# A change to a kernel

A Trainium2 kernel in raw Bass. Each change is traced through the code before it is run; then its result is given, and at the end why.

## The inputs

From the reference program:

~~~python
D_MODEL = 1024
BATCH = 1
SEQ = 256
DEPTH = 2
N_MIXERS = 2
N_NSA_LAYERS = (DEPTH + N_MIXERS - 1) // N_MIXERS
N_SSD_LAYERS = DEPTH // N_MIXERS
NSA_HEADS = 16
NSA_HEAD_DIM = 64
NSA_KV_GROUPS = 4
NSA_HEADS_PER_GROUP = NSA_HEADS // NSA_KV_GROUPS
COMP_BLOCK = 32
COMP_STRIDE = 16
COMP_HIDDEN = 256
SEL_BLOCK = 64
N_SELECT = 16
N_LOCAL_BLOCKS = 2
WINDOW = 512
N_BRANCHES = 3
WIN_Q_BLOCK = 128
SEL_Q_BLOCK = 16
NSA_Q_DIM = NSA_HEADS * NSA_HEAD_DIM
NSA_KV_DIM = NSA_KV_GROUPS * NSA_HEAD_DIM
NSA_PROJ_DIM = NSA_Q_DIM + 2 * N_BRANCHES * NSA_KV_DIM + NSA_HEADS * N_BRANCHES
SSD_EXPAND = 2
SSD_D_INNER = SSD_EXPAND * D_MODEL
SSD_HEAD_DIM = 64
SSD_HEADS = SSD_D_INNER // SSD_HEAD_DIM
SSD_GROUPS = 4
SSD_STATE = 128
SSD_CONV = 4
SSD_CHUNK = 128
SSD_CONV_DIM = SSD_D_INNER + 2 * SSD_GROUPS * SSD_STATE
SSD_PROJ_DIM = SSD_D_INNER + SSD_CONV_DIM + SSD_HEADS
FFN_HIDDEN = 2816
FFN_CONV = 3
RMS_EPS = 1e-6
NEG_INF = -1e30
SEL_FORCE = 1e9
DEPTH_2 = 1
CHUNK = 64
def setup_inputs(seed=0):
    out = dict(first_inputs(seed))
    for name, value in second_inputs(seed + 1).items():
        if name != "x":
            out[name + "_2"] = value
    return out
def setup_inputs(seed=0):
    import zlib
    import numpy as np
    out = dict(_drawn_inputs(seed))
    spreads = {}
    factors = {'ssd_conv_b': 2.93,
     'ssd_d': 3.053,
     'mem_norm_2': 35.19,
     'norm_pre_mix_2': 3.568,
     'norm_post_mix_2': 6.568,
     'norm_pre_ffn_2': 14.532,
     'norm_post_ffn_2': 91.483,
     'gdn_out_norm_2': 75.183}
    for name, (base, spread) in spreads.items():
        noise = np.random.default_rng([zlib.crc32(name.encode()), seed]).standard_normal(out[name].shape)
        drawn = base * np.exp(spread * noise) if base else spread * noise
        out[name] = __import__('jax').numpy.asarray(drawn.astype(out[name].dtype))
    for name, factor in factors.items():
        out[name] = (out[name] * factor).astype(out[name].dtype)
    return out
~~~

## The kernel

This version passes the check below. Parts that the changes do not touch are left out, as marked.

~~~python
import numpy as np
import concourse.bass as bass
from concourse import mybir
from contextlib import ExitStack
PROJ = [(hp, n) for hp in range(4) for n in range(4 - hp // 2)] + [(2, 3), (3, 3)]
def _plan():
    p = []
    def add(name, k0, nk, *cols):
        p.append((name, k0, nk, cols))
    def nsa_kv(i):
        add("nsa_in", 0, 8, (1024 + 256 * i, 256))
    for i in range(4):
# ... lines 13 to 111 left out
    def up(self, sem, *event, by=1):
        self.n[sem] = self.n.get(sem, 0) + by
        self.made[(sem, *event)] = self.n[sem]
        return self.handles(sem), by
    def at(self, sem, *event):
        return self.handles(sem), self.made.get((sem, *event), 1)
# ... lines 118 to 120 left out
    def then_inc(self, sem, by):
        return self
    def wait_ge(self, sem, value):
        return self
# ... lines 125 to 131 left out
    def wait_ge(self, sem, value):
        if self.seen.get(id(sem), 0) < value:
            self.seen[id(sem)] = value
            self.e.wait_ge(sem, value)
# ... lines 136 to 158 left out
class Split:
    def __init__(self, piece, ends):
        self.piece, self.ends, self.p = piece, ends, 0
    def one(self):
        if self.p < self.ends[-1]:
            self.piece(self.p)
            self.p += 1
    def to(self, chunk):
        while self.p < self.ends[min(chunk, len(self.ends) - 1)]:
            self.one()
def walk(order, streams, split):
    for c in order:
        if c == "T":
            split.one()
# ... lines 173 to 177 left out
def run(steps):
    for _ in steps:
        pass
PW, NRAW, NHL, AHEAD = 1024, 3, 4, 3
def build(nc, wall, x_d, mem_d, cols_d, rows_d, masks_d, neg_d, out_d):
# ... lines 183 to 186 left out
    ACTF = mybir.ActivationFunctionType
# ... lines 188 to 197 left out
    ENDS = np.cumsum([-(-n // PW) for n in sizes]).tolist()
    root = ExitStack()
    with root:
# ... lines 201 to 208 left out
        def up(sem, *event, by=1):
            return counts[0].up(sem, *event, by=by)
        def at(sem, *event):
            return counts[0].at(sem, *event)
# ... lines 213 to 217 left out
        banks = [root.enter_context(nc.psum_tensor(f"bank{i}", [128, 512], f32)) for i in range(8)]
# ... lines 219 to 231 left out
        xT = [sb([128, 8, 256], f32r, name="xT") for _ in range(2)]
# ... lines 233 to 235 left out
        xs = sb([128, 1024], name="xs")
        grow2 = sb([128, 1024], name="grow2")
        gains = (grow, grow2)
        ident, tri, tri64, blk64 = (masks[:, 128 * i:128 * i + 128] for i in range(4))
# ... lines 240 to 283 left out
        oT = [[x[:, :, 128 * t:128 * t + 128] for x in xT] for t in range(2)]
# ... lines 285 to 313 left out
        xde = xs[:, 0:512]
        y1 = xs[:, 512:1024]
# ... lines 316 to 350 left out
        DT = xs[:, :].rearrange("p (h t n) -> p h t n", h=8, t=2)
# ... lines 352 to 365 left out
        def wof(i):
            return [w[i % NHL][:, 0:sizes[i]].rearrange("p (k n) -> p k n", k=plan[i][2]) for w in (whi, wlo)]
        def low_on(i):
            return "pool.low" if i in POOL_LOW else "dve.low"
        def sp_load(e, i):
            if i >= NRAW:
                j = i - NRAW
                e.wait_ge(*at("act.high", ENDS[j] - 1))
                e.wait_ge(*at(low_on(j), ENDS[j] - 1))
            src = wall[offs[i]:offs[i] + 128 * sizes[i]].rearrange("(p n) -> p n", p=128)
            e.dma_start(raw[i % NRAW][:, 0:sizes[i]], src).then_inc(*up(f"raw{i % NRAW}", i, by=16))
        def act_high(e, p):
# ... lines 378 to 381 left out
            e.activation(whi[i % NHL][:, o:o + w], raw[i % NRAW][:, o:o + w], ACTF.Copy).then_inc(*up("act.high", p))
        def dve_low(e, p):
# ... lines 384 to 386 left out
            e.wait_ge(*at("act.high", p))
            e.tensor_tensor(wlo[i % NHL][:, o:o + w], raw[i % NRAW][:, o:o + w], whi[i % NHL][:, o:o + w],
                            SUB).then_inc(*up("dve.low", p))
        def pool_low(e, p):
# ... lines 391 to 393 left out
            e.wait_ge(*at("act.high", p))
            e.tensor_tensor(wlo[i % NHL][:, o:o + w], raw[i % NRAW][:, o:o + w], whi[i % NHL][:, o:o + w],
                            SUB).then_inc(*up("pool.low", p))
        def pe_three(e, out, a, b, start, stop):
            e.matmul(out, a[1], b[0], start=start, stop=False)
            e.matmul(out, a[0], b[1], start=False, stop=False)
            return e.matmul(out, a[0], b[0], start=False, stop=stop)
        def pe_ready(e, i):
            e.wait_ge(*at(low_on(i), ENDS[i] - 1))
        def pe_fm(e, i, bank, layer=None):
            pe_ready(e, i)
            w = wof(i)
            for m in range(2):
                for k in range(8):
                    if layer is not None and m == 0 and k % 4 == 0:
                        pe_input(e, layer, 1, k // 4)
                    t = pe_three(e, banks[bank][:, 256 * m:256 * m + 256], [v[:, k, 128 * m:128 * m + 128] for v in w],
                                 [x[:, k, :] for x in xT], k == 0, k == 7)
                if m == 0:
                    yield
            t.then_inc(*up("pe.proj", i))
        def pe_tm(e, i, bank, n, layer=None):
            pe_ready(e, i)
            w = wof(i)
            for s in range(2):
                if layer is not None:
                    pe_input(e, layer, s, 1)
                for k in range(8):
                    t = pe_three(e, banks[bank][:, 256 * s:256 * s + n], [x[:, k, 128 * s:128 * s + 128] for x in xT],
# ... lines 423 to 426 left out
        def pe_few(e, i, bank, n, layer=None):
            pe_ready(e, i)
            w = wof(i)
            for k in range(8):
                if layer is not None and k % 4 == 0:
                    pe_input(e, layer, 1, k // 4)
                r = pe_three(e, banks[bank][0:n, 0:256], [v[:, k, :] for v in w], [x[:, k, :] for x in xT], k == 0, k == 7)
            r.then_inc(*up("pe.proj", i))
        def pe_few_turn(e, src, bank, n):
            for t in range(2):
                r = e.matmul(banks[bank][:, 256 * t:256 * t + n], src[0:n, 128 * t:128 * t + 128], masks[0:n, 0:n],
                             start=True, stop=True)
            return r
        def pe_down(e, t, i, src, ks, base, start, stop, k0=0):
            pe_ready(e, i)
            w = wof(i)
            for n in range(2):
                for kk in range(2):
                    k = ks[kk]
                    d = pe_three(e, banks[base + n][:, :], [a[:, k, 128 * t:128 * t + 128] for a in src],
# ... lines 447 to 449 left out
            d.then_inc(*(up("pe.proj", i) if t else up("pe.proj", i, "first")))
        def act_gain(e, i, name):
            e.dma_start(gains[i][:, :], rowsrc(name)).then_inc(*up(f"gain{i}", name, by=16))
        def xs_of(k, t):
            return xs1 if t and k != 4 else xs
# ... lines 455 to 467 left out
        def dve_add_norm(e, a, t, gain, done):
            rv = rr[:, 2 * t:2 * t + 1]
            mp = halves(xs1 if t else xs)
# ... lines 471 to 495 left out
        def act_norm_sums(e, k, t, src, ready):
            if "act.norm" in counts[0].n:
                e.wait_ge(*last("act.norm"))
            for n in range(2):
                e.wait_ge(*at(*ready[n]))
                e.activation(sqj[:, 512 * n:512 * n + 512], src[:, 512 * n:512 * n + 512], ACTF.Square, scale=1.0 / 32,
# ... lines 502 to 509 left out
        def dve_norm_gain(e, k, t, n, src, gain, ready, turned=None):
# ... lines 511 to 514 left out
            e.tensor_tensor(halves(xs_of(k, t))[n], halves(src)[n], grow2[:, 512 * n:512 * n + 512], MUL).then_inc(
                *up("dve.norm", "y", k, t, n))
        def dve_norm_scale(e, k, t):
            e.wait_ge(*at("pool.norm", "sum", k, t))
            for n, v in enumerate(halves(xs_of(k, t))):
                e.wait_ge(*at("dve.norm", "y", k, t, n))
                e.tensor_scalar(v, v, rr[:, 2 * t + 1:2 * t + 2], None, MUL).then_inc(*up("dve.norm", "xs", k, t, n))
        def dve_norm(e, k, t, src, gain, ready, turned=None):
            dve_norm_gain(e, k, t, 0, src, gain, ready, turned)
            dve_norm_sums(e, k, t)
            dve_norm_gain(e, k, t, 1, src, gain, ready, turned)
# ... lines 526 to 528 left out
        def pe_norm_turn(e, k, t):
            for n in range(2):
                e.wait_ge(*at("dve.norm", "xs", k, t, n))
                for j in range(4):
                    c = 4 * n + j
                    r = e.transpose(tl(turn_bank(k, t, n), j), tl(xs_of(k, t), c), ident)
# ... lines 535 to 537 left out
        def act_norm_high(e, k, t, ns=range(2)):
            for n in ns:
                e.wait_ge(*at("pe.norm", k, t, n))
                e.activation(xT[0][:, 4 * n:4 * n + 4, 128 * t:128 * t + 128], four(turn_bank(k, t, n)),
                             ACTF.Copy).then_inc(*up("act.norm", "high", k, t, n))
        def dve_norm_low(e, k, t, ns=range(2)):
            for n in ns:
                hi, lo = [x[:, 4 * n:4 * n + 4, 128 * t:128 * t + 128] for x in xT]
                e.wait_ge(*at("act.norm", "high", k, t, n))
                e.tensor_tensor(lo, four(turn_bank(k, t, n)), hi, SUB).then_inc(*up("dve.norm", "low", k, t, n))
        def pe_input(e, k, t, n):
            e.wait_ge(*at("dve.norm", "low", k, t, n))
        def hready(a, t):
            return [("dve.norm", "h", a, t, n) for n in range(2)]
        def act_boundary(e, split, a, k, done, upto, early=0):
            for t in range(2):
                act_add_norm(e, a, t, done[t])
                for _ in range(early * t):
                    split.one()
                act_norm_sums(e, k, t, h[:, t, :], hready(a, t))
                if not early * t:
                    split.one()
                act_norm_high(e, k, t)
            split.to(upto)
        def dve_boundary(e, split, a, k, gain, gain2, done, upto, early=0, late=0):
            for t in range(2):
                if t:
                    for _ in range(early):
                        split.one()
                dve_add_norm(e, a, t, gain, done[t])
                dve_norm(e, k, t, h[:, t, :], gain2, hready(a, t))
                for _ in range(late * t):
                    split.one()
                dve_norm_low(e, k, t)
            split.to(upto)
# ... lines 573 to 576 left out
        def pe_busy(e, bank, n):
            for _ in range(n):
                e.matmul(banks[bank][:, 0:350], identb[:, :], negb[:, 0:350], start=True, stop=True)
        def pe_boundary(e, k, a=None):
            pe_norm_turn(e, k, 0)
# ... lines 582 to 602 stand in the diff
                            e.wait_ge(*at("dve.ffn", "tap", f, j - 4, s, 2, 1))
                        elif s == 0:
# ... lines 605 to 611 stand in the diff
                if mid:
                    mid(g)
                for t in range(2):
                    for j in held:
                        e.wait_ge(*at("dve.ffn", "low", f, j))
                        pe_down(e, t, c + j, gT, (2 * j, 2 * j + 1), 2 * t, j == 0, j == 10)
        def act_tap(e, f, j, s, dst):
            b = banks[ffn_banks(j)[s]][:, :].rearrange("p (m n) -> p m n", m=2)
            d = dst[:, :].rearrange("p (m n) -> p m n", m=2)
            e.wait_ge(*at("pe.proj", F_UP[f] + 2 * j + s))
# ... lines 622 to 627 left out
        def dve_tap(e, f, j, s, dst):
            b = banks[ffn_banks(j)[s]][:, :].rearrange("p (m n) -> p m n", m=2)
            d = dst[:, :].rearrange("p (m n) -> p m n", m=2)
# ... lines 631 to 636 left out
                    e.scalar_tensor_tensor(d[:, m, z:256], b[:, m, 0:256 - z], col(CONV[f], c + 2 - z), d[:, m, z:256], MUL,
                                           ADD).then_inc(*up("dve.ffn", "tap", f, j, s, z, m))
        def act_ffn(e, split, f, mid=None):
# ... lines 640 to 646 stand in the diff
                if CONV[f]:
                    act_tap(e, f, j, 1, cg[u])
                    e.wait_ge(*at("dve.ffn", "tap", f, j, 1, 2, 1))
# ... lines 650 to 657 left out
                e.activation(f2(gT[0][:, 2 * j:2 * j + 2, :]), pr[u][:, :], ACTF.Copy).then_inc(
                    *up("act.ffn", "high", f, j))
            for g, held in enumerate(down_groups()):
                if mid:
                    mid(g)
                for n, j in enumerate(held):
                    split.to(F_DOWN[f] + j + min(AHEAD, NHL - 1 - n))
        def dve_ffn(e, split, f, mid=None):
            c = F_UP[f]
            for j in range(11):
                u = j % 2
                split.to(c + 2 * j + AHEAD)
                if CONV[f]:
                    dve_tap(e, f, j, 0, cv[u])
                split.to(c + 2 * j + 1 + AHEAD)
# ... lines 673 to 684 left out
                e.wait_ge(*at("act.ffn", "high", f, j))
                e.tensor_tensor(f2(gT[1][:, 2 * j:2 * j + 2, :]), pr[u][:, :], f2(gT[0][:, 2 * j:2 * j + 2, :]),
                                SUB).then_inc(*up("dve.ffn", "low", f, j))
            for g, held in enumerate(down_groups()):
                if mid:
                    mid(g)
                for n, j in enumerate(held):
                    split.to(F_DOWN[f] + j + min(AHEAD, NHL - 1 - n))
        def ffn_done(f):
            return [(F_DOWN[f] + 10, "first"), (F_DOWN[f] + 10,)]
        C_OUT = at_mat["nsa_out"]
# ... lines 696 to 709 left out
        def pe_first(e):
            w = wof(0)
            out = [banks[0][:, 256 * m:256 * m + 256] for m in range(2)]
            for n in range(2):
                e.wait_ge(*at("act.high", n))
                for t in range(2):
                    e.wait_ge(*at("act.norm", "high", 0, t, n))
                for m in range(2):
                    for k in range(4 * n, 4 * n + 4):
                        e.matmul(out[m], w[0][:, k, 128 * m:128 * m + 128], xT[0][:, k, :], start=(m, k) == (0, 0), stop=False)
            for n in range(2):
                e.wait_ge(*at("dve.low", n))
                pe_input(e, 0, 1, n)
                for m in range(2):
                    for k in range(4 * n, 4 * n + 4):
                        e.matmul(out[m], w[1][:, k, 128 * m:128 * m + 128], xT[0][:, k, :], start=False, stop=False)
                        r = e.matmul(out[m], w[0][:, k, 128 * m:128 * m + 128], xT[1][:, k, :], start=False,
                                     stop=(m, k) == (1, 7))
            r.then_inc(*up("pe.proj", 0))
        def pe_nsa_in(e):
            pe_first(e)
            run(pe_fm(e, 1, 1))
            run(pe_fm(e, 2, 2))
            run(pe_tm(e, 3, 3, 256))
            e.wait_ge(*at("dve.norm", "low", 0, 0, 0))
            pe_few(e, 4, 4, 48)
            for c4 in range(2):
                e.wait_ge(*at("dve.nsa", "tx", c4))
                q = pe_fm(e, QC[c4], QB[c4])
# ... lines 739 to 742 left out
                run(q)
        def act_nsa_in(e, split):
            for kv in range(2):
                split.to(kv + AHEAD)
                act_shift(e, kv)
            split.to(4 + AHEAD)
            e.wait_ge(*at("pe.proj", 4))
            e.activation(aP[0][0:48, 0:256], banks[4][0:48, 0:256], ACTF.Sigmoid).then_inc(*up("act.nsa", "sigmoid"))
            for c4 in range(2):
                split.to(5 + c4 + AHEAD)
                if c4 == 0:
                    e.wait_ge(*at("pe.nsa", "gates"))
                    e.activation(gates[:, :, :].rearrange("p t (b h) -> p t b h", b=3),
                                 banks[4][:, :].rearrange("p (t n) -> p t n", t=2)[:, :, 0:48].rearrange(
                                     "p t (h b) -> p t b h", b=3), ACTF.Copy).then_inc(*up("act.nsa", "gates"))
                act_q(e, c4)
        def act_q(e, c4):
            e.wait_ge(*at("pe.proj", QC[c4]))
            e.activation(f2(qT[:, 2 * c4:2 * c4 + 2, :]), banks[QB[c4]][:, :], ACTF.Copy, scale=0.125).then_inc(
# ... lines 762 to 770 left out
        def dve_nsa_in(e, split):
            for kv in range(2):
                split.to(kv + AHEAD)
                e.wait_ge(*at("pe.proj", kv))
                e.tensor_copy(Tx[:, 512 * kv:512 * kv + 512], banks[kv][:, :]).then_inc(*up("dve.nsa", "tx", kv))
            split.to(2 + AHEAD)
            dve_k(e, 0)
            split.to(3 + AHEAD)
            dve_v(e, 0)
            split.to(6 + AHEAD)
# ... lines 781 to 866 left out
        def pe_turn(e, n):
            k, W = heads_of(n)
            e.wait_ge(*at("dve.att", "scale", n))
            for kb in range(W // 128):
                for i in range(k):
                    r = e.transpose(tl(wbank(n), kb * k + i), tl(aP[place(n)], i * (W // 128) + kb), ident)
            r.then_inc(*up("pe.att", "turn", n))
        def act_turned(e, n):
            if copies(n) == "act.att":
# ... lines 876 to 878 left out
                e.activation(aPT[n % NPT][:, :], wbank(n)[:, :], ACTF.Copy).then_inc(*up("act.att", "turned", n))
# ... lines 880 to 909 left out
        def act_close(e, t):
            e.wait_ge(*at("pe.proj", KV[1][0] + 1))
            for a in range(2):
                e.wait_ge(*at("pe.att", "close", t, a))
                e.activation(oT[t][0][:, 4 * a:4 * a + 4, :], four(banks[6 + a]), ACTF.Copy).then_inc(
# ... lines 915 to 946 left out
        def pe_hidden(e, kv):
# ... lines 948 to 950 left out
            for c2 in range(2):
                yield
                i = C_CMP[kv] + c2
                pe_ready(e, i)
                w = wof(i)
# ... lines 956 to 958 left out
                for k in range(8):
                    j = 8 * c2 + k
                    r = pe_three(e, hb, [x[:, 60 * j:60 * j + 128] for x in X], [v[:, k, :] for v in w], j == 0, j == 15)
# ... lines 962 to 996 left out
        def act_hidden(e, kv):
# ... lines 998 to 1001 left out
            e.activation(X[0][:, 0:960], Xf, ACTF.Copy).then_inc(*up("act.cmp", "high", kv))
# ... lines 1003 to 1010 left out
            e.activation(hid[:, :], banks[0][0:60, 0:256], ACTF.Copy).then_inc(*up("act.cmp", "hid", kv))
# ... lines 1012 to 1020 left out
        def dve_hidden(e, kv):
# ... lines 1022 to 1027 left out
            e.wait_ge(*at("act.cmp", "high", kv))
# ... lines 1029 to 1051 left out
            if kv == 0:
                e.wait_ge(*at("pool.nsa", "kcz"))
                for par in range(2):
                    src = banks[0][64 * par:64 * par + 64, 0:60].rearrange("p (g c) -> p g c", g=4)[:, par::2, :]
                    e.tensor_copy(kcz[64 * par:64 * par + 64, par::2, :], src).then_inc(*up("dve.cmp", "kc", par))
# ... lines 1057 to 1061 left out
        def pool_hidden(e, kv):
# ... lines 1063 to 1068 left out
            for g in range(4):
                src = D2[kv][:, g, :].rearrange("p (c j e) -> p c j e", c=16, e=2)[:, :, :, 0]
                for hf in range(2):
                    r = e.tensor_tensor(xf[:, g, :, 8 * hf:8 * hf + 8], src[:, hf:hf + 15, :],
# ... lines 1073 to 1076 left out
        def pe_cmp_tile(e, t):
# ... lines 1078 to 1096 left out
            for a in range(2):
                r = e.transpose(banks[t][0:120, 128 * a:128 * a + 128], cp[:, t, 120 * a:120 * a + 120], ident)
# ... lines 1099 to 1101 left out
        def act_cmp_tile(e, t):
# ... lines 1103 to 1111 left out
            e.activation(cpT[:, t, :], banks[t][0:120, 0:256], ACTF.Copy).then_inc(*up("act.cmp", "turned", t))
# ... lines 1113 to 1224 left out
        def act_conv(e, sem, key, dst, bank, tile0, cname, stride, bias):
# ... lines 1226 to 1234 left out
        def dve_conv_tap(e, asem, sem, key, s, dst, bank, tile0, cname, stride):
# ... lines 1236 to 1244 left out
        def act_silu(e, asem, sem, key, dst, u):
            e.wait_ge(*at(sem, "tap", *key, 3, 1))
            e.activation(cvt[u], dst, ACTF.Tanh).then_inc(*up(asem, "tanh", *key))
        def dve_silu(e, asem, sem, key, dst, u):
            e.wait_ge(*at(asem, "tanh", *key))
            e.scalar_tensor_tensor(dst, cvt[u], 1.0, dst, ADD, MUL).then_inc(*up(sem, "silu", *key))
        def dve_soft_a(e, sem, dst, src, bias_row, n, sc):
            e.tensor_tensor(dst, src, bias_row.unsqueeze(1).to_broadcast([128, 2, n]), ADD).then_inc(*up(sem, "soft", 0))
            e.wait_ge(*last(sem))
            e.tensor_scalar(sc, dst, -1.0, None, MUL).then_inc(*up(sem, "soft", 1))
            e.wait_ge(*last(sem))
            e.tensor_tensor(sc, sc, dst, ALU.min).then_inc(*up(sem, "soft", 2))
# ... lines 1257 to 1261 left out
        def dve_soft_b(e, asem, sem, dst, sc):
            e.wait_ge(*at(asem, "soft", 1))
            e.scalar_tensor_tensor(dst, dst, 0.0, sc, ALU.max, ADD).then_inc(*up(sem, "soft", 3))
        C_S = at_mat["ssd_in"]
        C_DT = C_S + 1
        C_SO = at_mat["ssd_out"]
# ... lines 1268 to 1277 left out
        def pe_ssd_first(e):
# ... lines 1279 to 1284 left out
            for k in range(8):
                if k % 4 == 0:
                    e.wait_ge(*at("act.high", ENDS[C_S + 1] + k // 4))
# ... lines 1288 to 1295 left out
            pe_few_turn(e, xs, 3, 32).then_inc(*up("pe.ssd", "dt"))
# ... lines 1297 to 1311 left out
        def act_ssd_first(e, split):
# ... lines 1313 to 1315 left out
            e.activation(xs[0:32, 0:256], banks[3][0:32, 0:256], ACTF.Copy).then_inc(*up("act.ssd", "dt"))
# ... lines 1317 to 1321 left out
            e.activation(part[0], banks[7][0:96, 0:256], ACTF.Copy).then_inc(*up("act.ssd", "part", 0))
# ... lines 1323 to 1327 left out
            e.activation(part[1], rest[0], ACTF.Copy).then_inc(*up("act.ssd", "part", 1))
# ... lines 1329 to 1392 left out
        def act_ssd_conv(e, g, n):
            dst, bank, tiles = sconv(g, n)
# ... lines 1395 to 1419 left out
        def dve_ssd_conv(e, g, n):
            dst, bank, tiles = sconv(g, n)
# ... lines 1422 to 1428 left out
        def dve_z(e, g, i):
            dst = zs2[g % 2][:, :, 256 * i:256 * i + 256]
# ... lines 1431 to 1471 left out
        def pe_ssd_scan(e, g):
            xc, bcn = xc2[g % 2], bcn2[g % 2]
            for t in range(2):
# ... lines 1475 to 1490 left out
                if t == 0:
                    e.transpose(b6[:, 0:128], bcn[:, 0, 0:128], ident).then_inc(*up("pe.scan", "B", g))
# ... lines 1493 to 1518 left out
        def act_ssd_scan(e, g):
# ... lines 1520 to 1522 left out
            for t in range(2):
                yield
                if t == 0:
# ... lines 1526 to 1528 left out
                    e.activation(Bt[:, :], banks[6][:, 0:128], ACTF.Copy).then_inc(*up("act.scan", "Bt", g))
                yield
                if t == 0:
                    e.wait_ge(*at("pe.scan", "state", g))
                    e.wait_ge(*(at("pe.scan", "inter", g - 1) if g else at("pool.ssd", "segs", 1, 2)))
                    e.activation(stT[:, :], banks[5][:, :], ACTF.Copy).then_inc(*up("act.scan", "state", g))
# ... lines 1535 to 1545 left out
            for t in range(2):
# ... lines 1547 to 1550 left out
                r.then_inc(*up("act.scan", "high", g, t))
            yield
        def dve_ssd_scan(e, g):
# ... lines 1554 to 1584 left out
                    e.tensor_tensor(yy[t][:, :], yy[t][:, :], y1, ADD).then_inc(*up("dve.scan", "both", g))
# ... lines 1586 to 1598 left out
            for t in range(2):
                e.wait_ge(*at("act.scan", "high", g, t))
# ... lines 1601 to 1646 left out
        C_GO = at_mat["out2"]
# ... lines 1648 to 1706 left out
        def act_mem_turned(e, n):
# ... lines 1708 to 1710 left out
            e.activation(mPT[n % 2][:, :], banks[4 + n % 2][:, :], ACTF.Copy).then_inc(*up("act.mem", "turned", n))
# ... lines 1712 to 1757 left out
        def act_mem_end(e):
            for t in range(2):
                e.wait_ge(*at("pe.mem", "y", t))
                e.activation(ygT[0][:, 8:12, 128 * t:128 * t + 128], four(banks[4 + t]), ACTF.Copy).then_inc(
                    *up("act.mem", "high", t))
        def dve_mem_end(e):
            for t in range(2):
                e.wait_ge(*at("act.mem", "high", t))
# ... lines 1766 to 1769 left out
        def pe_gdn_in(e):
# ... lines 1771 to 1778 left out
            for i in range(2):
                q = pe_fm(e, C_G + 1 + i, 2 + i)
                next(q)
                if i == 0:
                    e.wait_ge(*at("act.gdn", "gates"))
                    pe_few_turn(e, xs, 0, 16).then_inc(*up("pe.gdn", "gates"))
# ... lines 1785 to 1803 left out
        def act_gdn_in(e, split, done):
# ... lines 1805 to 1817 left out
            e.activation(xs[0:16, 0:256], banks[0][0:16, 0:256], ACTF.Copy).then_inc(*up("act.gdn", "gates"))
# ... lines 1819 to 1822 left out
            for i in range(2):
                split.to(C_G + 1 + i + AHEAD)
                e.wait_ge(*at("pe.proj", C_G + 1 + i))
                e.activation(f2(qmT[:, 2 * i:2 * i + 2, :]), banks[2 + i][:, :], ACTF.Copy).then_inc(*up("act.gdn", "qm", i))
# ... lines 1827 to 1833 left out
            for n in range(2):
                e.wait_ge(*at("dve.gdn", "decay", n))
                e.activation(xs[:, 512 * n:512 * n + 512], xs[:, 512 * n:512 * n + 512], ACTF.Exp).then_inc(
                    *up("act.gdn", "decay", n))
        def dve_gdn_in(e, split, done):
# ... lines 1839 to 1847 left out
            for i in range(2):
                split.to(C_M + i + AHEAD)
                e.wait_ge(*at("pe.proj", C_M + i))
                e.tensor_copy(f2(kmT[:, 2 * i:2 * i + 2, :]), banks[4 + i][:, :]).then_inc(*up("dve.gdn", "km", i))
            for i in range(2):
                split.to(C_M + 2 + i + AHEAD)
# ... lines 1854 to 1859 left out
            split.to(C_G + AHEAD)
# ... lines 1861 to 1869 left out
            split.to(C_G + 2 + AHEAD)
# ... lines 1871 to 1888 left out
        def pj(hp, n):
            return PROJ.index((hp, n))
# ... lines 1891 to 1897 left out
        def pe_gproj(e, j):
# ... lines 1899 to 1903 left out
            yield from (pe_fm(e, C_G + 3 + j, j % 2) if n < 3 else pe_tm(e, C_G + 3 + j, j % 2, 256))
            for _ in range(5 if n < 3 else 2):
                yield
        def act_gproj(e, j):
# ... lines 1908 to 1916 left out
            if n < 3:
# ... lines 1918 to 1921 left out
                act_silu(e, "act.gproj", "dve.gproj", (j,), conv_of(j)[0], CONVS.index(j) % 2)
# ... lines 1923 to 1926 left out
        def dve_gproj(e, j):
# ... lines 1928 to 1930 left out
            if n < 3:
# ... lines 1932 to 1934 left out
                dve_silu(e, "act.gproj", "dve.gproj", (j,), conv_of(j)[0], CONVS.index(j) % 2)
            else:
                dst = zt2[hp % 2][:, :, :]
                e.wait_ge(*at("act.gproj", "z", hp))
                e.scalar_tensor_tensor(dst, dst, 1.0, banks[j % 2][:, :].rearrange("p (t n) -> p t n", t=2), ADD,
# ... lines 1940 to 1959 left out
        def pe_chain(e, hp):
# ... lines 1961 to 1970 left out
            for x, i, t in X:
                r = e.transpose(w512(B)[:, x, :], kT[:, i, 128 * t:128 * t + 128], ident)
# ... lines 1973 to 1997 left out
            for x, i, t in X:
                r = e.transpose(w512(B)[:, x, :], vT[:, i, 128 * t:128 * t + 128], ident)
# ... lines 2000 to 2003 left out
            for x, i, t in X:
                for p0 in both:
                    r = e.matmul(w64(half_bank(A, 0))[p0:p0 + 64, x, :], Ct[0][p0:p0 + 64, x, :],
                                     ident[p0:p0 + 64, p0:p0 + 64], start=True, stop=True)
# ... lines 2008 to 2081 left out
            for x, i, t in X:
                r = e.transpose(w512(B)[:, x, :], vn[:, x, :], ident)
            r.then_inc(*up(pe, "turn", hp))
            yield
        def act_chain(e, hp):
# ... lines 2087 to 2099 left out
            for x in range(4):
                i, t = x // 2, x % 2
                r = e.activation(c["kbg"][:, x, :], w512(B)[:, x, :], ACTF.Copy, scale=eG[:, t, 2 * hp + i:2 * hp + i + 1])
# ... lines 2103 to 2108 left out
            for x in range(4):
                r = e.activation(c["vb"][:, x, :], w512(B)[:, x, :], ACTF.Copy, scale=c["sk"][:, x:x + 1])
# ... lines 2111 to 2113 left out
            for l in range(1, 6):
# ... lines 2115 to 2117 left out
                e.activation(c["Ym"], w64(half_bank(A, 0)), ACTF.Copy).then_inc(*up(act, "Y", hp, l))
# ... lines 2119 to 2121 left out
            e.activation(c["vn"][:, :, :], w512(A), ACTF.Copy).then_inc(*up(act, "vn", hp))
# ... lines 2123 to 2133 left out
            e.activation(ygT[0][:, 2 * hp:2 * hp + 2, :], B[:, :].rearrange("p (h n) -> p h n", h=2), ACTF.Copy,
                         scale=col("gon", 0)).then_inc(*up(act, "high", hp))
            yield
        def dve_chain(e, hp):
# ... lines 2138 to 2207 left out
                        e.tensor_copy(S, A[:, 0:256].rearrange("p (h d) -> p h d", h=2)).then_inc(*up(dve, "S", hp, n))
# ... lines 2209 to 2222 left out
            e.wait_ge(*at(act, "high", hp))
# ... lines 2224 to 2274 left out
        def pe_gdn_out(e, c, ts):
            ks = GKS[c]
            for t in ts:
# ... lines 2278 to 2284 left out
                pe_down(e, t, C_GO + c, ygT, ks, 2 * t, c == 0, c == 5)
                yield
        def fill(proj, down):
# ... lines 2288 to 2291 left out
        NSA_ORDER = {
            "pe": (
                "scbbbbbctttcccbbbbbsssbtccbbbbbbcttttbbbbbsssbsssbbcccvbbbbbbbttttvbbbbbsssttttsssvsssvttttvtttssstvssst"
# ... lines 2295 to 2304 stand in the diff
        SSD_ORDER = {
            "pe": (
                "bbbbbbbabbbbbbbabbbbbbbbbbbaabbbbbbababbbbbaaaaabbbaabaabbbbbbaaaabbbbbbaabaabbbbbaabaaabbaaaabbaaaabbbb"
# ... lines 2308 to 2358 left out
        def scalar(e):
            split = Split(lambda p: act_high(e, p), ENDS)
            e.dma_start(ident, masks_d[:, 0:128]).then_inc(*up("ident", by=16))
# ... lines 2362 to 2367 left out
            split.one()
            act_norm_high(e, 0, 1)
            split.to(2)
# ... lines 2371 to 2374 left out
            act_gain(e, 1, "g_ffn0")
            walk(NSA_ORDER["act"], {"s": scoring(nothing, lambda n: act_exp(e, n)),
                             "t": turning(nothing, lambda n: act_turned(e, n)),
                             "v": valuing(nothing, lambda t: act_close(e, t), four_steps()),
# ... lines 2379 to 2386 stand in the diff
            e.wait_ge(*at("dve.norm", "y", 1, 1, 1))
            act_gain(e, 1, "g_ssd")
            act_ffn(e, split, 0)
            act_boundary(e, split, 1, 2, ffn_done(0), C_S + 2, 2)
            act_ssd_first(e, split)
            e.wait_ge(*at("dve.norm", "mp", 1, 1, 0))
            act_gain(e, 0, "p_ssd")
            e.wait_ge(*at("dve.norm", "y", 2, 1, 1))
            act_gain(e, 1, "g_ffn1")
# ... lines 2396 to 2402 stand in the diff
            act_gain(e, 1, "g_mem")
            e.wait_ge(*at("pe.norm", 3, 1, 1))
            e.dma_start(memx[:, :, :], mem_d.rearrange("(t p) d -> p t d", p=128)).then_inc(*up("mem", by=16))
            act_ffn(e, split, 1, lambda g: act_mem_rows(e, g))
            act_gdn_in(e, split, ffn_done(1))
            e.wait_ge(*at("dve.norm", "mp", 3, 1, 0))
            act_gain(e, 0, "p_gdn")
            e.wait_ge(*at("dve.norm", "y", 5, 1, 1))
            act_gain(e, 1, "g_ffn2")
            walk(GDN_ORDER["act"], {**{s: chains(i, lambda hp: act_chain(e, hp)) for i, s in enumerate("ab")},
# ... lines 2413 to 2419 stand in the diff
            for t in range(2):
                act_add_norm(e, 5, t, ffn_done(2)[t])
        def vector(e):
            split = Split(lambda p: dve_low(e, p), ENDS)
# ... lines 2424 to 2431 left out
            split.one()
            dve_norm_low(e, 0, 1)
            split.to(2)
            e.wait_ge(*at("negf"))
            e.tensor_copy(negb[:, :], negf[:, 0:negf_w - 1]).then_inc(*up("dve.const", "negb"))
            e.wait_ge(*at("ident"))
            e.tensor_copy(identb[:, :], ident).then_inc(*up("dve.const", "identb"))
            e.memset(valid[:, :], 1.0).then_inc(*up("dve.const", "one"))
            e.wait_ge(*at("dve.const", "one"))
# ... lines 2441 to 2450 left out
                             "t": turning(lambda n: dve_scale(e, n), lambda n: dve_turned(e, n)),
                             "v": valuing(nothing, lambda t: dve_close(e, t), four_steps()),
                             "b": dve_nsa_cmp(e), "c": dve_nsa_side(e)}, split)
# ... lines 2454 to 2459 stand in the diff
            dve_ssd_first(e, split)
# ... lines 2461 to 2467 stand in the diff
                             "c": fill(lambda j: dve_gproj(e, j), no_steps),
# ... lines 2469 to 2475 stand in the diff
        def gpsimd(e):
            split = Split(lambda p: pool_low(e, p), ENDS)
            e.memset(nhalf[:, :], -0.5).then_inc(*up("pool.const", "nhalf"))
# ... lines 2479 to 2485 left out
            split.to(C_OUT + 3 + AHEAD)
# ... lines 2487 to 2489 left out
            split.to(C_S + 4)
            pool_ssd_parts(e)
            walk(SSD_ORDER["pool"], {"a": scans(no_seg, lambda g: pool_ssd_scan(e, g)), "b": iter(())}, split)
            split.to(C_SO + 7 + AHEAD)
# ... lines 2494 to 2496 left out
            split.to(C_G + 2 + AHEAD)
# ... lines 2498 to 2502 left out
        def tensor(e):
            split = Split(lambda p: None, ENDS)
            e.wait_ge(*at("ident"))
            for _ in range(16):
                e.matmul(banks[0][:, 0:128], ident, ident, start=True, stop=True)
            pe_boundary(e, 0)
            for _ in range(8):
                e.matmul(banks[0][:, 0:128], ident, ident, start=True, stop=True)
# ... lines 2511 to 2513 left out
            walk(NSA_ORDER["pe"], {"s": scoring(lambda m: pe_scores(e, m), nothing),
                             "t": turning(nothing, lambda n: pe_turn(e, n)),
                             "v": valuing(lambda m: pe_values(e, m), lambda t: pe_close(e, t), pe_nsa_down(e, 1, 2)),
# ... lines 2517 to 2525 stand in the diff
                             "b": projs(lambda g: pe_ssd_proj(e, g), lambda c, ts: pe_ssd_down(e, c, ts))}, split)
            e.wait_ge(*at("dve.scan", "low", 3, 1))
            for t, c in ((0, 6), (0, 7), (1, 5), (1, 6), (1, 7)):
                pe_down(e, t, C_SO + c, ysT, (2 * c, 2 * c + 1), 2 * t, False, c == 7)
# ... lines 2530 to 2532 left out
            walk(GDN_ORDER["pe"], {**{s: chains(i, lambda hp: pe_chain(e, hp)) for i, s in enumerate("ab")},
                             "c": fill(lambda j: pe_gproj(e, j), lambda c, ts: pe_gdn_out(e, c, ts)),
                             "p": first_pair(lambda j: pe_gproj(e, j)),
                             "m": mem_attention(lambda n: pe_mem_scores(e, n), lambda n: pe_mem_turn(e, n), lambda n: pe_mem_values(e, n), lambda: pe_mem_end(e))}, split)
            run(pe_gdn_out(e, 5, (0,)))
            for c in (3, 4, 5):
                run(pe_gdn_out(e, c, (1,)))
# ... lines 2540 to 2561 left out
def kernel(**inputs):
# ... lines 2563 to 2593 left out
    rows = {"p_nsa": ng[0, 1], "p_ffn0": ng[0, 3], "p_ssd": ng[1, 1], "p_ffn1": ng[1, 3],
            "p_gdn": a["norm_post_mix_2"][0], "p_ffn2": a["norm_post_ffn_2"][0], "dtb": a["ssd_dt_bias"][0],
            "g_nsa": ng[0, 0], "g_ffn0": ng[0, 2], "g_ssd": ng[1, 0], "g_ffn1": ng[1, 2], "g_mem": a["mem_norm_2"],
            "g_gdn": a["norm_pre_mix_2"][0], "g_ffn2": a["norm_pre_ffn_2"][0],
# ... lines 2598 to 2609 left out
~~~

## The check

Each version is built for the chip and then run in the instruction-level simulator with its race detector on. The run must end, and the outputs must be finite and agree with the reference within bounds. A version can fail by a data race, a semaphore race, a deadlock, NaN or inf, wrong values, a read of memory that it has not written, or a refusal by the build. The simulator fills memory that was never written with NaN and refuses most reads of bytes that still belong to an earlier tile. The race detector takes semaphore waits and drains, with what follows from them, as order. Queue order serves between TensorE's matmuls and transposes, except in the row-tile case below; on another engine it does not order a compute instruction's write after an earlier compute instruction's read, whatever the distance. It also counts as data races, when nothing orders them, two engines on one PSUM bank and 32-partition quadrant, reads included; two matmuls from different row tiles of one tiling mode into one bank and quadrant; and two Pool instructions in which different Q7 cores both read or both write the same 16 partitions, the cores being counted from each operand's start partition. A wait on an engine's compute instruction covers its earlier compute instructions. Most reads of SBUF or PSUM bytes last written under another tensor's name are refused, padding included.

## Change 1, to the kernel above

~~~diff
--- before.py
+++ after.py
@@ -582,21 +582,66 @@
             if a is not None:
                 e.wait_ge(*at("dve.norm", "mp", a, 0, 0))
                 e.wait_ge(*at("act.norm", "add", a, 0, 1))
-                pe_busy(e, 0, 39)
+                pe_fill_first(e, FFN_AT.index(k), k)
+                pe_busy(e, 0, 6)
             pe_norm_turn(e, k, 1)
             if a is not None:
                 pe_busy(e, 0, 3)
         F_UP = [at_mat[f"up{f}"] for f in range(3)]
         F_DOWN = [at_mat[f"down{f}"] for f in range(3)]
+        FFN_AT = (1, 3, 6)
         CONV = ("fc0", "fc1", None)
         HOLD = 3
+        def fill_of(s, t):
+            return banks[4 + s][:, 256 * t:256 * t + 256], xs[:, 512 * s + 256 * t:512 * s + 256 * t + 256]
+        def pe_fill_first(e, f, k):
+            c = F_UP[f]
+            pe_ready(e, c)
+            pe_input(e, k, 0, 1)
+            w = wof(c)
+            for n in range(8):
+                pe_three(e, fill_of(0, 0)[0], [x[:, n, 0:128] for x in xT], [v[:, n, :] for v in w], n == 0, n == 7)
+            w = wof(c + 1)
+            for n in range(8):
+                if n % 4 == 0:
+                    e.wait_ge(*at("act.high", ENDS[c] + n // 4))
+                e.matmul(fill_of(1, 0)[0], xT[1][:, n, 0:128], w[0][:, n, :], start=n == 0, stop=False)
+                e.matmul(fill_of(1, 0)[0], xT[0][:, n, 0:128], w[0][:, n, :], start=False, stop=False)
+        def pe_fill_rest(e, f, k):
+            c = F_UP[f]
+            w = wof(c)
+            for n in range(8):
+                if n % 4 == 0:
+                    pe_input(e, k, 1, n // 4)
+                r = pe_three(e, fill_of(0, 1)[0], [x[:, n, 128:256] for x in xT], [v[:, n, :] for v in w], n == 0, n == 7)
+            r.then_inc(*up("pe.fill", f, 0))
+            pe_ready(e, c + 1)
+            w = wof(c + 1)
+            for n in range(8):
+                e.matmul(fill_of(1, 0)[0], xT[0][:, n, 0:128], w[1][:, n, :], start=False, stop=n == 7)
+            for n in range(8):
+                r = pe_three(e, fill_of(1, 1)[0], [x[:, n, 128:256] for x in xT], [v[:, n, :] for v in w], n == 0, n == 7)
+            r.then_inc(*up("pe.fill", f, 1))
+            pe_fill_turn(e, f, 0)
+        def pe_fill_turn(e, f, s):
+            e.wait_ge(*at("act.fill", f, s))
+            for t in range(2):
+                for m in range(2):
+                    o = 256 * m + 128 * t
+                    r = e.transpose(banks[s][:, o:o + 128], fill_of(s, t)[1][:, 128 * m:128 * m + 128], ident)
+            r.then_inc(*up("pe.proj", F_UP[f] + s))
+        def act_fill(e, f, s):
+            e.wait_ge(*at("pe.norm", FFN_AT[f], 0, 1))
+            e.wait_ge(*at("pe.fill", f, s))
+            e.activation(xs[:, 512 * s:512 * s + 512], banks[4 + s][:, :], ACTF.Copy).then_inc(*up("act.fill", f, s))
         def ffn_banks(j):
             return (2 * j) % 8, (2 * j + 1) % 8
         def down_groups():
             return [[c] for c in range(11 - HOLD)] + [list(range(11 - HOLD, 11))]
         def pe_ffn(e, f, k, mid=None):
             c = F_UP[f]
-            for j in range(11):
+            pe_fill_rest(e, f, k)
+            for j in range(1, 11):
                 for s, b in enumerate(ffn_banks(j)):
                     if j >= 4:
                         if CONV[f]:
@@ -605,7 +650,9 @@
                             e.wait_ge(*at("act.ffn", "silu", f, j - 4))
                         else:
                             e.wait_ge(*at("dve.ffn", "prod", f, j - 4))
-                    run(pe_fm(e, c + 2 * j + s, b, None if j or s else k))
+                    run(pe_fm(e, c + 2 * j + s, b))
+                    if (j, s) == (1, 0):
+                        pe_fill_turn(e, f, 1)
             c = F_DOWN[f]
             e.wait_ge(*at("dve.ffn", "prod", f, 9))
             for g, held in enumerate(down_groups()):
@@ -640,7 +687,12 @@
             c = F_UP[f]
             for j in range(11):
                 u = j % 2
+                if j == 0:
+                    split.to(c + 2)
+                    act_fill(e, f, 0)
                 split.to(c + 2 * j + AHEAD)
+                if j == 0:
+                    act_fill(e, f, 1)
                 if CONV[f]:
                     act_tap(e, f, j, 0, cv[u])
                 split.to(c + 2 * j + 1 + AHEAD)
@@ -2295,10 +2347,10 @@
                 "tttvsssttttvsssttttvsssttttvttttvcccvttttcvvcvvvcccvTTTTTTTTTTTTTTTTTTbss"),
             "act": (
                 "TssbbsTTTTTcccTbbbbTbbbbbbbbcccsssTtttbbbbbbTttttTTbbbbbTTssbbsTsssbbbbTbbbTTbbbbttttttttssssssttttsstvv"
-                "vvvtttstsssttttsssttttsssttttsssttttttttsssttttvvvvvvvvvcccccccccccccvvvv"),
+                "vvvtttstsssttttsssttttsssttttsssttttttttsssttttvvvvvvvvvccccccccccccTTcvvvv"),
             "dve": (
                 "sssbbbTTtTTTTbbbbbbTTbtssbbbbbttstTbbbbtbbcccccccccttbTbbTsssbbssTsbbcccttbbbbbttbbttsssttsssttsstttstvv"
-                "vvvsssttttsssttttsssttttsssttttttttssTTsTttttTTTvvvvvvvvvcccccccbbbttvvvv"),
+                "vvvsssttttsssttttsssttttsssttttttttssTTsTttttTTTvvvvvvvvvccccccTTcbbbttvvvv"),
             "pool": (
                 "bbbbbbbbbbbbbcccccccccccccccccccTTTTTTTTTTTTTTTTTTbbbbbbbbbbbbbbbbbbbbbbbbb"),
         }
@@ -2379,8 +2431,8 @@
                              "b": act_nsa_cmp(e), "c": act_nsa_side(e)}, split)
             split.to(C_OUT + 4)
             act_add_norm(e, 0, 1, (C_OUT + 3,))
+            split.to(C_OUT + 5)
             act_norm_sums(e, 1, 1, h[:, 1, :], hready(0, 1))
-            split.one()
             act_norm_high(e, 1, 1)
             e.wait_ge(*at("dve.norm", "mp", 0, 1, 0))
             act_gain(e, 0, "p_ffn0")
@@ -2396,7 +2448,7 @@
             walk(SSD_ORDER["act"], {"a": scans(lambda g, t: act_seg(e, g, t), lambda g: act_ssd_scan(e, g)),
                              "b": projs(lambda g: act_ssd_proj(e, g), no_steps)}, split)
             split.to(C_SO + 8)
-            act_boundary(e, split, 2, 3, [(C_SO + 7, "first"), (C_SO + 7,)], C_SO + 7 + AHEAD)
+            act_boundary(e, split, 2, 3, [(C_SO + 7, "first"), (C_SO + 7,)], C_SO + 7 + AHEAD, 1)
             e.wait_ge(*at("dve.norm", "mp", 2, 1, 0))
             act_gain(e, 0, "p_ffn1")
             e.wait_ge(*at("dve.norm", "y", 3, 1, 1))
@@ -2413,7 +2465,7 @@
                              "c": fill(lambda j: act_gproj(e, j), no_steps),
                              "p": first_pair(lambda j: act_gproj(e, j)),
                              "m": mem_attention(lambda n: act_mem_exp(e, n), lambda n: n % 2 or act_mem_turned(e, n), nothing, lambda: act_mem_end(e))}, split)
-            act_boundary(e, split, 4, 6, [(C_GO + 5, "first"), (C_GO + 5,)], C_GO + 5 + AHEAD)
+            act_boundary(e, split, 4, 6, [(C_GO + 5, "first"), (C_GO + 5,)], C_GO + 5 + AHEAD, 1)
             e.wait_ge(*at("dve.norm", "mp", 4, 1, 0))
             act_gain(e, 0, "p_ffn2")
             act_ffn(e, split, 2)
@@ -2454,6 +2506,7 @@
             split.to(C_OUT + 4)
             dve_add_norm(e, 0, 1, "p_nsa", (C_OUT + 3,))
             dve_norm(e, 1, 1, h[:, 1, :], "g_ffn0", hready(0, 1))
+            split.one()
             dve_norm_low(e, 1, 1)
             dve_ffn(e, split, 0)
             dve_boundary(e, split, 1, 2, "p_ffn0", "g_ssd", ffn_done(0), C_S + 2, 1, 1)
@@ -2461,7 +2514,7 @@
             walk(SSD_ORDER["dve"], {"a": scans(no_seg, lambda g: dve_ssd_scan(e, g)),
                              "b": projs(lambda g: dve_ssd_proj(e, g), no_steps)}, split)
             split.to(C_SO + 8)
-            dve_boundary(e, split, 2, 3, "p_ssd", "g_ffn1", [(C_SO + 7, "first"), (C_SO + 7,)], C_SO + 7 + AHEAD)
+            dve_boundary(e, split, 2, 3, "p_ssd", "g_ffn1", [(C_SO + 7, "first"), (C_SO + 7,)], C_SO + 7 + AHEAD, 0, 1)
             dve_ffn(e, split, 1, lambda g: dve_mem_rows(e, g))
             dve_gdn_in(e, split, ffn_done(1))
             walk(GDN_ORDER["dve"], {**{s: chains(i, lambda hp: dve_chain(e, hp)) for i, s in enumerate("ab")},
@@ -2469,7 +2522,7 @@
                              "p": first_pair(lambda j: dve_gproj(e, j)),
                              "m": mem_attention(lambda n: dve_mem_max(e, n), lambda n: n % 2 and dve_mem_turned(e, n), lambda n: dve_mem_out(e, n), lambda: dve_mem_end(e))}, split)
             e.wait_ge(*at("dve.chain1", "low", 3))
-            dve_boundary(e, split, 4, 6, "p_gdn", "g_ffn2", [(C_GO + 5, "first"), (C_GO + 5,)], C_GO + 5 + AHEAD)
+            dve_boundary(e, split, 4, 6, "p_gdn", "g_ffn2", [(C_GO + 5, "first"), (C_GO + 5,)], C_GO + 5 + AHEAD, 0, 1)
             dve_ffn(e, split, 2)
             for t in range(2):
                 dve_add_norm(e, 5, t, "p_ffn2", ffn_done(2)[t])
@@ -2517,9 +2570,10 @@
                              "b": pe_nsa_cmp(e), "c": pe_nsa_side(e)}, split)
             for n in (NU - 2, NU - 1):
                 e.wait_ge(*at(copies(n), "turned", n))
-            pe_busy(e, 4, 39)
+            pe_fill_first(e, 0, 1)
+            pe_busy(e, 0, 6)
             pe_norm_turn(e, 1, 1)
-            pe_busy(e, 4, 3)
+            pe_busy(e, 0, 3)
             pe_ffn(e, 0, 1)
             pe_ssd_first(e)
             walk(SSD_ORDER["pe"], {"a": scans(lambda g, t: pe_seg(e, g, t), lambda g: pe_ssd_scan(e, g)),
~~~

### Trace

1. Hunks in order.
 - `pe_boundary`: 39 fillers on bank 0 become `pe_fill_first` plus 6.
 - New helpers: `fill_of` (banks 4 and 5, halves of `xs`), `pe_fill_first`, `pe_fill_rest`, `pe_fill_turn`, `act_fill`; new semaphores `pe.fill` and `act.fill`.
 - `pe_ffn`: j=0 is replaced, and `pe_fill_turn(f, 1)` follows chunk c+2.
 - `act_ffn`: two `act_fill` calls at j=0.
 - `NSA_ORDER`: `TT` moves two weight pieces earlier on act and dve.
 - scalar: `split.to(C_OUT + 5)` before the sums; `early=1` at k=3 and k=6.
 - vector: one `split.one()` before `dve_norm_low(e, 1, 1)`; `late=1` at k=3 and k=6.
 - tensor, k=1: fillers move from bank 4 to bank 0, with `pe_fill_first` in front.

2. Layout. `fill_of(s, t)` is tokens of t by 256 features at bank 4+s, columns 256t. `act_fill` copies all 512 columns to `xs[:, 512*s:512*s+512]`. The turn for (t, m) reads `xs` columns 512s+256t+128m and writes bank s at 256m+128t. `pe_fm` put feature half m at 256m with tokens 0..255 inside it. For s=1, t=1, m=1: xs columns 896..1023, bank 1 columns 384..511, the same place. The readers see the old layout.

3. Arithmetic. The old product was lo·x_hi + hi·x_lo + hi·x_hi. Chunk c uses `pe_three` with operands swapped, so the same three terms arise. Chunk c+1, t=0: `xT[1]`·w0 and `xT[0]`·w0 first, then `xT[0]`·w1 in the rest. All three terms are present.

4. Do starts in one bank harm an open group? Bank 4: group t=0 ends at n=7, then t=1 starts; the Trainium skill's PSUM page says a first matmul clears bits over the bank, not data, so the finished half stays. Bank 5: t=0 starts in `pe_fill_first`, stays open over 6 fillers on bank 0 and `pe_norm_turn(k, 1)`, and continues with `start=False`. No printed start hits bank 5 before its stop. `turn_bank` is left out, so whether it names bank 5 for t=1 cannot be read. Within `pe_fill_rest`, t=1's start comes after t=0's last matmul.

5. Banks 4 and 5 before the fill. `pe_input(e, k, 0, 1)` waits for the last low half of t=0, hence for both t=0 turn banks to be read by ACT and DVE. At k=1 the retained `e.wait_ge(*at(copies(n), "turned", n))` for the last two units precedes it, closing the unit banks' copies.

6. Bank 0 at k=1: is it still read when `pe_busy(e, 0, 6)` runs? Low (1,0,1) on DVE follows DVE's add of t=0, and itself waits for act high, which follows ACT's add of t=0. Those reads are covered. The three fillers after `pe_norm_turn(e, 1, 1)` require that turn bank (1,1,·) is not 0; that definition is left out. The same fillers already ran on bank 0 at k=3 and 6, but k is an argument, so this remains a small doubt.

7. `xs` before `act_fill`. Its wait on `pe.norm` (k,0,1) puts it after the t=0 transposes; t=1 uses `xs1` since k is not 4. DVE's writes precede those transposes. The turns wait for `act.fill`. Later xs writers in the memory rows or next boundary come after down or tap work that waited for later `pe.proj` counts, past both turns. Name and dtype are those of `pe_norm_turn`'s source.

8. Banks after the fill. Chunk c+2 writes bank 2, then turn 1 writes bank 1 after `act.fill` 1. j=2 writes banks 4 and 5 after both `act.fill` waits. Banks 2 and 3 held the t=1 down sums; `pe_input(e, k, 1, ...)` in the rest covers their readers. j=4 still waits for j=0's taps, or for its silu (bank 0) and product (bank 1), before banks 0 and 1.

9. Counts. `pe.proj` now runs c, c+2, c+1, c+3. `at` looks up the value recorded per event, so a wait for c+1 asks for the count after c+2. One engine increments it, in order; no wait can be met by another event.

10. Deadlock at k=3. PE needs low c and both high pieces of c+1 before turning t=1. ACT: `split.to(C_SO + 8)` covers c. For t=0, `early * t` is 0, so one piece of c+1 is taken; for t=1, `range(1)` takes the second before `act_norm_high(e, 3, 1)`. DVE has c low from `split.to(C_SO + 8)` and its late piece needs only the first high piece. Slot c+1 needs C_SO+5, finished by the five `pe_down` calls before the boundary. k=6 has the same form, with `C_GO` and `pe_gdn_out` first.

11. k=1. ACT's `split.to(C_OUT + 5)` lies before its high (1,1). DVE's extra piece waits for that, and ACT needs nothing from it. `pe_fill_first` asks only for low c, covered by dve's `split.to(C_OUT + 4)` or by Pool.

12. The `TT`. `ENDS` covers chunks of two pieces; act's string had 18 T, as dve's and PE's have. From chunk 9 that reaches chunk 18, plausibly C_OUT+3, so TT would be up0's first chunk. With NHL = 4 its slot needs C_OUT finished for t=1. Does that need ACT work behind TT? Each of act and dve has 18 v with four last, matching `four_steps()` after the close, so closes precede TT. On PE the last four v are `vvv` then `v` after `ccc`, so C_OUT for t=1 is issued before the norm turn that the last act `c` would await. DVE's trailing `tt` follow its close, which already required all values; they should be spent steps. The generators are left out, but the counts point to no cycle.

13. FFN start. ACT: c+2 (slot c-2), fill 0, c+3 (slot c-1), fill 1, tap. PE: rest of chunk c needs low c and t=1 lows; fires `pe.fill` 0; then low c+1, which DVE reaches before c+3. `act.fill` 0 releases turn 0 and `pe.proj` c, which c+4's slot needs. c+5's slot needs `pe.proj` c+1: PE needs low c+2 and `act.fill` 1, both ahead. No cycle.

14. `FFN_AT.index(k)` fails for k outside (1, 3, 6) if `a` is given. Calls at k=2 or 5 are not printed; `pe_ssd_first` shows its own waits on `act.high` at `ENDS[C_S + 1]`, as an own boundary would. `pe_boundary(e, 0)` has `a` None.

15. Weighing. No printed line gives a failure. The riskiest new access is the open group in bank 5 with banks 4 and 5 reused; `pe_input(e, k, 0, 1)` and the `turned` waits close the earlier reads. What remains is the unseen `turn_bank` at k=1 and the early TT. The forecast is a pass.

Verdict before the run: it passes the check (chance of passing: 73 in 100).

### Result

The version passed the check. It also gave the right result on a Trainium2 chip.

## Why change 1 passed

A near version failed with a data race:

~~~text
PsumBankConflict: PSUM bank conflict (core 0): PE WRITE(bank4) and the earlier Activation READ(bank4) both use PSUM bank 4, partitions 0-31, and nothing orders them: the earlier instruction is Activation instruction #185 and engine PE is only synchronized with Activation instructions through #179.
Prior Instruction I-913 : ACT Activation wait:S[pe.fill]>=1 out=[dt.float32@xs26_set:[[1024, 128], [1, 256]]] in=[dt.float32@bank4_set:[[512, 128], [1, 256]], 0, 1, 0] func=ActivationFunctionType.Copy  update:S[act.fill]++1
[cut]
~~~

From that version to this one:

~~~diff
--- before.py
+++ after.py
@@ -601,6 +601,5 @@
             w = wof(c)
             for n in range(8):
-                r = pe_three(e, fill_of(0, 0)[0], [x[:, n, 0:128] for x in xT], [v[:, n, :] for v in w], n == 0, n == 7)
-            r.then_inc(*up("pe.fill", f, 0, 0))
+                pe_three(e, fill_of(0, 0)[0], [x[:, n, 0:128] for x in xT], [v[:, n, :] for v in w], n == 0, n == 7)
             w = wof(c + 1)
             for n in range(8):
@@ -616,17 +615,16 @@
                     pe_input(e, k, 1, n // 4)
                 r = pe_three(e, fill_of(0, 1)[0], [x[:, n, 128:256] for x in xT], [v[:, n, :] for v in w], n == 0, n == 7)
-            r.then_inc(*up("pe.fill", f, 0, 1))
+            r.then_inc(*up("pe.fill", f, 0))
             pe_ready(e, c + 1)
             w = wof(c + 1)
             for n in range(8):
-                r = e.matmul(fill_of(1, 0)[0], xT[0][:, n, 0:128], w[1][:, n, :], start=False, stop=n == 7)
-            r.then_inc(*up("pe.fill", f, 1, 0))
+                e.matmul(fill_of(1, 0)[0], xT[0][:, n, 0:128], w[1][:, n, :], start=False, stop=n == 7)
             for n in range(8):
                 r = pe_three(e, fill_of(1, 1)[0], [x[:, n, 128:256] for x in xT], [v[:, n, :] for v in w], n == 0, n == 7)
-            r.then_inc(*up("pe.fill", f, 1, 1))
+            r.then_inc(*up("pe.fill", f, 1))
             pe_fill_turn(e, f, 0)
         def pe_fill_turn(e, f, s):
-            for t in range(2):
-                e.wait_ge(*at("act.fill", f, s, t))
+            e.wait_ge(*at("act.fill", f, s))
+            for t in range(2):
                 for m in range(2):
                     o = 256 * m + 128 * t
@@ -634,9 +632,7 @@
             r.then_inc(*up("pe.proj", F_UP[f] + s))
         def act_fill(e, f, s):
-            for t in range(2):
-                e.wait_ge(*at("pe.norm", FFN_AT[f], 0, 1))
-                e.wait_ge(*at("pe.fill", f, s, t))
-                src, dst = fill_of(s, t)
-                e.activation(dst, src, ACTF.Copy).then_inc(*up("act.fill", f, s, t))
+            e.wait_ge(*at("pe.norm", FFN_AT[f], 0, 1))
+            e.wait_ge(*at("pe.fill", f, s))
+            e.activation(xs[:, 512 * s:512 * s + 512], banks[4 + s][:, :], ACTF.Copy).then_inc(*up("act.fill", f, s))
         def ffn_banks(j):
             return (2 * j) % 8, (2 * j + 1) % 8
~~~

The place most easily broken is ACT's evacuation of bank 4, because both token halves of chunk c share it: columns 0..255 and 256..511, all partitions. In this version `r.then_inc(*up("pe.fill", f, 0))` sits only on the last matmul of the t=1 half. `act_fill` waits for it and then copies all 512 columns. `pe_fill_turn(e, f, 0)` waits for `act.fill`, and the same for s=1 before j=2 reuses banks 4 and 5. PE and ACT therefore alternate by whole bank.

The near version incremented `pe.fill` after the t=0 half, in `pe_fill_first`. The message shows I-913 admitted by `S[pe.fill]>=1`, reading 256 columns of bank4, while a PE write to bank4 was synchronized with Activation only through #179, not #185. The write is not named; likely it is a t=1 matmul of `pe_fill_rest`, whose `act.fill` waits came only in the later turn.

The rule comes from the Trainium skill's PSUM page and the check: two engines on one bank and quadrant collide even on disjoint columns, reads included. The page reports error 1004 and wrong reads on trn2. The near version on a chip: not run. The passing version was right on a chip.

The trace in hindsight. The forecast was right. Steps 2 and 8 carry most of it: the copy covers all 512 columns, and banks 4 and 5 are rewritten only "after both `act.fill` waits". No step asks outright whether ACT could read bank 4 between its two halves, the near version's fault.

Step 11 is false in "asks only for low c": `pe_fill_first` also waits for `pe_input(e, k, 0, 1)` and for two `act.high` pieces of chunk c+1. At k=1 ACT's `split.to(C_OUT + 5)` supplies those pieces.

Steps 4 and 6 left `turn_bank` open, and step 12 rested on left-out generators and a guess at the chunk number; step 14 rested on unprinted calls. The pass shows no fault there under the check.

To carry over. When two halves of one PSUM bank are filled by separate matmul groups and another engine evacuates them, check that the signal admitting the reader comes after the last write to the whole bank, and that the next write waits for the read.
